# A change to a kernel

A Trainium2 kernel in raw Bass. Each change is traced through the code before it is run; then its result is given, and at the end why.

## The inputs

From the reference program:

~~~python
D_MODEL = 1024
BATCH = 1
SEQ = 256
DEPTH = 2
CHUNK = 64
HEAD_DIM = 64
N_SELF_HEADS = 12
N_DIFF_HEADS = 6
N_MEM_HEADS = 4
N_MEM = 256
SELF_WIDTH = N_SELF_HEADS * HEAD_DIM
MEM_WIDTH = N_MEM_HEADS * HEAD_DIM
IN_WIDTH = 3 * SELF_WIDTH + MEM_WIDTH
LEFT_CHUNKS = 8
BAND = (LEFT_CHUNKS + 1) * CHUNK
REL_CLIP = 128
N_REL = 2 * REL_CLIP + 1
Q_BLOCK = 128
D_FF = 2816
ROPE_THETA = 10000.0
EPS = 1e-6
NEG_INF = -1e30
N_MIXERS = 2
N_A_LAYERS = (DEPTH + 1) // 2
N_B_LAYERS = DEPTH // 2
DEPTH_2 = 1
N_MIXERS_2 = 3
N_LAYERS_A = len(range(0, DEPTH_2, N_MIXERS_2))
N_LAYERS_B = len(range(1, DEPTH_2, N_MIXERS_2))
N_LAYERS_C = len(range(2, DEPTH_2, N_MIXERS_2))
DEEPNORM_ALPHA = (2.0 * DEPTH_2) ** 0.25
DEEPNORM_BETA = (8.0 * DEPTH_2) ** -0.25
LN_EPS = 1e-5
A_HEADS = 8
A_HEAD_DIM = D_MODEL // A_HEADS
MOBA_BLOCK = 256
MOBA_TOPK = 3
MOBA_Q_CHUNK = 16
REL_BUCKETS = 32
REL_MAX_DIST = 128
B_GROUPS = 8
B_WIDTH = 2 * D_MODEL
B_CHUNK = 128
C_HEADS = 4
C_CHUNK = 64
def setup_inputs(seed=0):
    out = dict(first_inputs(seed))
    for name, value in second_inputs(seed + 1).items():
        if name != "x":
            out[name + "_2"] = value
    return out
def setup_inputs(seed=0):
    import zlib
    import numpy as np
    out = dict(_drawn_inputs(seed))
    spreads = {}
    factors = {'mem_norm': 6.696,
     'mem_q_norm': 8.0,
     'mem_k_norm': 8.0,
     'a_q_norm': 4.641,
     'a_k_norm': 6.18,
     'b_q_norm': 2.953,
     'b_k_norm': 2.827,
     'b_lambda_k1': 2.8,
     'b_lambda_k2': 2.752,
     'b_subln': 3.146,
     'moe_b_router_2': 2.833,
     'moe_b_gate_up_2': 8.0,
     'moe_b_down_2': 8.0}
    for name, (base, spread) in spreads.items():
        noise = np.random.default_rng([zlib.crc32(name.encode()), seed]).standard_normal(out[name].shape)
        drawn = base * np.exp(spread * noise) if base else spread * noise
        out[name] = __import__('jax').numpy.asarray(drawn.astype(out[name].dtype))
    for name, factor in factors.items():
        out[name] = (out[name] * factor).astype(out[name].dtype)
    return out
~~~

## The kernel

This version passes the check below. Parts that the changes do not touch are left out, as marked.

~~~python
from contextlib import ExitStack
import math
import numpy as np
import concourse.bass as bass
from concourse import mybir
F32 = mybir.dt.float32
F32R = mybir.dt.float32r
BF16 = mybir.dt.bfloat16
I32 = mybir.dt.int32
ALU = mybir.AluOpType
ACT = mybir.ActivationFunctionType
AX = mybir.AxisListType
P = 128
D = 1024
KT = D // P
# ... lines 16 to 22 left out
N_E = 32
# ... lines 24 to 38 left out
CH = 2048
RAW = 6
CUT = 3
# ... lines 42 to 50 left out
EXPERT_C = 6
SLOTS = 64
ROUNDS = S // SLOTS
EV = ROUNDS * N_E
QUADS = N_E // 4
ROUND_C = N_E * EXPERT_C
RING = 8
PAIRS = N_E // 2
PIECES = N_E - 3
GATHERS = N_E + 2
BIAS_STEP = 3
# ... lines 62 to 68 stand in the diff
def n_diff(groups, n):
    return sum(g["diff"] for g in groups[:n + 1])
def build(nc, a, out):
    with ExitStack() as ctx:
# ... lines 73 to 84 stand in the diff
        ident = sb("ident", [P, P])
        gcol = sb("gcol", [P, 80])
        grow = sb("grow", [P, P])
        qscale = sb("qscale", [P, 4])
        stat = sb("stat", [P, 16])
        bias_parts = sb("bias_parts", [96, 2 * D], BF16)
        tables = ExitStack()
        bt = sb("bt", [P, 1024], stack=tables)
        bc = bt[:, 0:512]
        tables.close()
        router_rows = ExitStack()
        wr = sb("wr", [P, KT, N_E], stack=router_rows)
        lg_row = sb("lg_row", [P, N_E], stack=router_rows)
        router_rows.close()
        h_rows = sb("h_rows", [P, 2, 512])
        before_experts = ExitStack()
# ... lines 101 to 111 left out
        before_experts.close()
# ... lines 113 to 122 left out
        late = ExitStack()
        down_bias = sb("down_bias", [N_E, D], stack=late)
        y_part = ExitStack()
        y_hi = sb("y_hi", [P, 512], F32R, y_part)
        y_part.close()
# ... lines 128 to 142 left out
        late.close()
        router_turned = ExitStack()
        centred_T = sb("centred_T", [P, TB, KT, P], stack=router_turned)
        router_turned.close()
        turned_rows = ExitStack()
        xT_hi = sb("xT_hi", [P, KT, S], F32R, turned_rows)
        xT_lo = sb("xT_lo", [P, KT, S], F32R, turned_rows)
        ffn = ExitStack()
# ... lines 151 to 156 left out
        ffn.close()
        att = ExitStack()
# ... lines 159 to 165 left out
        att.close()
        moe, first_gain, first_bias = ExitStack(), ExitStack(), ExitStack()
        kept_0 = sb("kept_0", [P, CH], stack=moe)
        ln0_gain = sb("ln0_gain", [P, D], stack=first_gain)
        first_gain.close()
        xs_even = sb("xs_even", [P, KT, 2, SLOTS], stack=moe)
        kept_1 = sb("kept_1", [P, CH], stack=moe)
        ln0_bias = sb("ln0_bias", [P, D], stack=first_bias)
        first_bias.close()
        xs_odd = sb("xs_odd", [P, KT, 2, SLOTS], stack=moe)
        late_raw = sb("late_raw", [P, 2, CH], stack=moe)
        kept_more = sb("kept_more", [P, 2, CH], stack=moe)
# ... lines 178 to 182 left out
        up_last = xs_odd[:].rearrange("p k e s -> p (k e s)")[:, 0:512]
        m_sig, m_u, m_u_last = gate_part, up_part, up_last
        ln1_gain, ln1_bias = kept_more[:, 0, 0:D], kept_more[:, 0, D:2 * D]
        halves_of = lambda t: t.rearrange("p (k n) -> p k n", k=2)
        kept = ([halves_of(kept_0[:])[:, 0], halves_of(kept_0[:])[:, 1], halves_of(kept_1[:])[:, 0], halves_of(kept_1[:])[:, 1]],
                [kept_more[:, k // 2, (k % 2) * D:(k % 2 + 1) * D] for k in range(4)])
# ... lines 189 to 194 stand in the diff
        ps = ctx.enter_context(nc.psum_tensor("ps", [P, 8, 512], F32))
        qk_flat = qkT[:].rearrange("p a b -> p (a b)")
        rel_rows = probT[:].rearrange("p a b c -> p (a b c)")
        strip = more_raw.rearrange("p (h w) -> p h w", h=8)
        strip_b = nat[:, 0, :].rearrange("p (h w) -> p h w", h=4)
        mem = prob[:].rearrange("p a b c -> p (a b c)").rearrange("p (b d) -> p b d", b=TB)
        ext = nc.dram_tensor("ext", (3, 12, 512), F32)
        raw_loaded = [sem(f"raw_loaded{i}") for i in range(RAW)]
        hi_made, lo_made, chunk_used = sem("hi_made"), sem("lo_made"), sem("chunk_used")
# ... lines 204 to 259 left out
        slot_loaded = [sem(f"slot_loaded{k}") for k in range(RING)]
        block = ctx.enter_context(nc.Block())
        c_ffn1 = lambda i: i * LAYER_C
        c_kv = lambda i: i * LAYER_C + FFN_C
        c_in = lambda i: c_kv(i) + KV_C
        c_out = lambda i: c_in(i) + IN_C
        c_ffn2 = lambda i: c_out(i) + OUT_C
        c_moba = 2 * LAYER_C
        c_moba_out = c_moba + MOBA_IN_C
# ... lines 269 to 278 stand in the diff
        strip_parts = [w[:, (c_out(0) + 2) % CUT, :].rearrange("p (h w) -> p h w", h=8) for w in (w_hi, w_lo)]
        T_FFN1, T_MEM, T_MIX, T_O, T_FFN2 = range(5)
        t_of = lambda i, which: 4 * i + which - (i == 0 and which == T_FFN2)
        t_moba, t_moe = 9, 10
        n_of = lambda i, which: 4 * i + (which if which < 3 else 3)
        normed_of = lambda i, which: 2 * i + which - T_MEM
# ... lines 285 to 323 left out
        def _(sp):
            def load_chunk(c, src, laps=0, shape=None):
                if not isinstance(laps, int) or c + LAP * laps >= RAW:
                    sp.wait_ge(lo_made, LAP * laps + (c - RAW + 1))
                dst = raw[:, c % RAW, :].rearrange("p (a n) -> p a n", a=shape)
                sp.dma_start(dst, src).then_inc(raw_loaded[c % RAW], 16)
            def ffn_chunks(c0, wg, wu, wd):
                gsrc = lambda w, j: w.rearrange("(k p) f -> p k f", p=P)[:, :, bass.ds(j * 256, 256)]
                dsrc = lambda j: wd.rearrange("(j k p) n -> j p k n", p=P, k=2)[j]
                dsl = lambda j: wd[bass.ds(j * 256, 256), :].rearrange("(k p) n -> p k n", p=P)
                if c0 == 0:
                    first = raw[:, 0, :].rearrange("p (a n) -> p a n", a=KT)
                    sp.dma_start(first[:, 0:4, :], gsrc(wg, 0)[:, 0:4, :]).then_inc(first_loaded, 16)
                    sp.dma_start(first[:, 4:8, :], gsrc(wg, 0)[:, 4:8, :]).then_inc(raw_loaded[0], 16)
# ... lines 338 to 363 left out
            def load_strips(n, dst, h0, heads):
                for h in range(heads):
                    src = bass.AP(ext, (n * 12 + h0 + h) * 512, [[1, P], [1, REL_W]])
                    sp.dma_start(dst[:, h, :], src).then_inc(strip_loaded, 16)
            tok = lambda t: t.rearrange("(b p) d -> p b d", p=P)
            rows = lambda v, n: bass.AP(v.tensor, v.offset, [[0, P], [1, n]])
# ... lines 370 to 406 left out
            product_chunks(c_moba, a["a_w_in_2"][0], range(2))
            store_rows(1, 8)
            load_strips(1, strip, 0, 8)
            product_chunks(c_moba + 4, a["a_w_in_2"][0], range(2, 6))
            product_chunks(c_moba_out, a["a_w_out_2"][0], range(2))
            def expert_chunk(part, e, j, t, laps=0):
# ... lines 413 to 424 stand in the diff
                    expert_chunk("gate_up", N_E - 1, j, t + j, laps)
                for j in range(2):
                    expert_chunk("down", N_E - 2, j, t + 4 + j, laps)
                own_rows = lambda j: a["moe_w_down_2"][0][N_E - 1, 512 * j:512 * (j + 1), :].rearrange("(p k) n -> p k n", k=4)
                sp.wait_ge(chunk_used, used_no(t + 6, laps) - RING)
                src, dst = own_rows(0), slots[(t + 6) % RING].rearrange("p (a n) -> p a n", a=4)
                sp.dma_start(dst[:, 0:2, :], src[:, 0:2, :]).then_inc(ahead_rows, 16)
                sp.dma_start(dst[:, 2:4, :], src[:, 2:4, :]).then_inc(slot_loaded[(t + 6) % RING], 16)
                sp.wait_ge(chunk_used, used_no(t + 7, laps) - RING)
                src, dst = own_rows(1), slots[(t + 7) % RING].rearrange("p (a n) -> p a n", a=4)
                sp.dma_start(dst[:, 0:2, :], src[:, 0:2, :]).then_inc(first_rows, 16)
# ... lines 436 to 448 stand in the diff
                sp.dma_start(halves_of(t[:]), whole_rows(0)[:, 2 * h:2 * h + 2, :]).then_inc(kept_loaded[0], 16)
            sp.wait_ge(lo_made, MOE_C0 - RAW + 2)
            expert_chunk("gate_up", 0, 0, 0)
            sp.wait_ge(scored, u_moba + 4)
            expert_chunk("gate_up", 0, 2, 2)
            expert_chunk("gate_up", 0, 3, 3)
            sp.wait_ge(lo_made, MOE_C0 - RAW + 4)
            expert_chunk("gate_up", 0, 1, 1)
            sp.wait_ge(o_made, u_moba + 4)
            sp.dma_start(ln0_gain[:], rows(a["ln_g_2"][0, 0], D)).then_inc(moe_loaded, 16)
            sp.dma_start(ln0_bias[:], rows(a["ln_b_2"][0, 0], D)).then_inc(moe_loaded, 16)
            sp.dma_start(masks[:], a["c_masks"]).then_inc(moe_loaded, 16)
            sp.dma_start(wr[:], a["moe_w_router_2"][0].rearrange("(k p) e -> p k e", p=P)).then_inc(moe_loaded, 16)
            sp.dma_start(lg_row[:], rows(a["moe_b_router_2"][0], N_E)).then_inc(moe_loaded, 16)
            sp.dma_start(kept_more[:].rearrange("p a (k n) -> p (a k) n", k=2), whole_rows(1)).then_inc(kept_loaded[1], 16)
# ... lines 464 to 473 stand in the diff
            sp.wait_ge(crowd_made, 1)
            more = sp.value_load(crowd_i[0:1, 0:1], min_val=0, max_val=ROUNDS - 1)
            for e in range(1, LOOP_S[0]):
                step_loads(e, e)
            with sp.Fori(0, LOOPS) as it:
                for s in LOOP_S:
# ... lines 480 to 482 left out
            def more_loads(r):
                laps = round_laps(r)
                for j in range(4):
                    expert_chunk("gate_up", 0, j, j, laps)
# ... lines 487 to 495 left out
            sp.wait_ge(chunk_used, ROUND_C * more + (MOE_C0 + KEPT_T[1] + 1))
# ... lines 497 to 547 left out
        def _(sc):
            def cut(c, laps=0):
                sc.wait_ge(raw_loaded[c % RAW], 16 * (c // RAW + 1) + 16 * laps)
                if c >= CUT:
                    sc.wait_ge(chunk_used, c + 1 + LAP * laps - CUT)
                sc.activation(w_hi[:, c % CUT, :], raw[:, c % RAW, :], ACT.Copy).then_inc(hi_made, 1)
# ... lines 554 to 616 left out
            def project(g0, c0, order, dst, heads_of=None, before_read=None, turned=()):
                for n, col in enumerate(order):
# ... lines 619 to 633 left out
                    sc.wait_ge(chunk_used, c + 2)
# ... lines 635 to 662 left out
            def attend(u0, groups, later_tiles=None, ending=None):
# ... lines 664 to 692 left out
                def remainder():
                    sc.wait_ge(ext_stored, 16)
                    if u0 == 0:
                        sc.wait_ge(heads_ready, 4)
                        sc.wait_ge(chunk_used, c_out(0))
# ... lines 698 to 795 left out
            for r, name, n in ((64, "mem_q_norm", 2), (66, "mem_k_norm", 2), (68, "a_q_norm", 1), (69, "a_k_norm", 1)):
                sc.dma_start(grow[r:r + n, :].rearrange("i (h d) -> i h d", h=2),
                             bass.AP(a[name].tensor, a[name].offset, [[HD, n], [0, 2], [1, HD]])).then_inc(rows_loaded, 16)
            sc.dma_start(grow[70:78, :], a["ln_b_2"][0, 0].rearrange("(k p) -> k p", p=P)).then_inc(rows_loaded, 16)
            sc.wait_ge(eps_made, 2)
            for i in range(2):
# ... lines 802 to 804 left out
                if i == 0:
# ... lines 806 to 808 left out
                    sc.activation(w_hi[:, 0, 0:CH // 2], raw[:, 0, 0:CH // 2], ACT.Copy).then_inc(first_hi, 1)
                    turn(0, gain0[T_FFN1], 0, range(1, 2))
                    sc.wait_ge(raw_loaded[0], 16)
                    sc.activation(w_hi[:, 0, CH // 2:CH], raw[:, 0, CH // 2:CH], ACT.Copy).then_inc(hi_made, 1)
# ... lines 813 to 821 left out
                sc.wait_ge(chunk_used, c_kv(i) + 2)
# ... lines 823 to 853 left out
            def read_gate(t, laps):
                sc.wait_ge(chunk_used, used_no(t, laps))
# ... lines 856 to 864 left out
            def outputs(e, par, t, laps, bank=2):
                sc.wait_ge(pickT_made, e + 1)
                sc.wait_ge(chunk_used, used_no(t, laps))
                sc.activation(y_hi[:], ps[:, bank, :], ACT.Identity, scale=slot_gate[:, par:par + 1]).then_inc(y_hi_made, 1)
            def step(base, s, laps):
                e, t = base + s, step_t(s)
# ... lines 871 to 877 stand in the diff
                gate_rows(e)
                turned_picks(e, 0)
                sc.wait_ge(m_act_made, e + 1)
                read_gate(t + 3, laps)
                gate_rows(e + 1, 0)
                sc.wait_ge(m_gu_made, e + 2)
                outputs(e, 0, t + 5, laps)
                sc.wait_ge(scattered, r + 1)
                turned_picks(e + 1, 1)
            def last_outputs(r):
                outputs(N_E * r + N_E - 1, 1, step_t(N_E - 2) + 7, round_laps(r), 0)
# ... lines 889 to 919 left out
        def _(ve):
            def cut(c, laps=0):
                ve.wait_ge(hi_made, c + 1 + LAP * laps)
                ve.tensor_tensor(w_lo[:, c % CUT, :], raw[:, c % RAW, :], w_hi[:, c % CUT, :].bitcast(F32),
                                 ALU.subtract).then_inc(lo_made, 1)
            def cut_half(c, h):
                cols = slice(h * CH // 2, (h + 1) * CH // 2)
                ve.wait_ge(hi_made, c + 1)
                ins = ve.tensor_tensor(w_lo[:, c % CUT, cols], raw[:, c % RAW, cols], w_hi[:, c % CUT, cols].bitcast(F32),
# ... lines 929 to 955 left out
            def ffn_step(g, c, slot, laps=0):
                by_block = lambda t: t.rearrange("p (f s) -> p f s", f=2)
                over = row_scale[:].unsqueeze(1).to_broadcast([P, 2, S])
                own = gated[:, slot, :]
                ve.wait_ge(chunk_used, c + 1 + LAP * laps)
                ve.tensor_tensor(by_block(own), by_block(ps[:, 2 * slot, :]), over, ALU.mult).then_inc(gate_scaled, 1)
                ve.wait_ge(sig_made, g + 1)
                ve.tensor_tensor(own, own, sig[:, slot, :], ALU.mult).then_inc(gated_made, 1)
                ve.wait_ge(gated_made, 2 * g + 1)
                ve.tensor_tensor(by_block(own), by_block(own), over, ALU.mult).then_inc(gated_made, 1)
                ve.wait_ge(gated_made, 2 * g + 2)
                ve.wait_ge(chunk_used, c + 2 + LAP * laps)
# ... lines 968 to 971 left out
            def ffn_phase(f, c0, others=(), last=None, first_tile=None):
# ... lines 973 to 997 left out
                for h in range(2):
                    if h and first_tile:
                        first_tile()
                    ve.wait_ge(*((down_half, 2 * f + 2), (chunk_used, c0 + FFN_C))[h])
# ... lines 1002 to 1004 left out
            def project(g0, c0, n_groups, add=None, heads_of=None, stats=None, before_heads=None, before_second=None,
                        after_cuts=None, outs_before=0, bank0=4, first_tile=None):
                for n in range(n_groups):
# ... lines 1008 to 1029 left out
                    if n == n_groups - 1:
                        for b in range(TB):
                            if b and first_tile:
                                first_tile()
                            ve.wait_ge(*((out_half, outs_before + 1), (chunk_used, c + 2))[b])
# ... lines 1035 to 1042 left out
                    ve.wait_ge(chunk_used, c + 2)
# ... lines 1044 to 1053 left out
            def head_norms(i, n):
                def step(ins):
                    ins.then_inc(head_step, 1)
                    head_steps[0] += 1
# ... lines 1058 to 1086 left out
                if i == 1 and n > 1:
# ... lines 1088 to 1101 left out
                    h0, h1 = slice(0, HD // 2), slice(HD // 2, HD)
# ... lines 1103 to 1106 left out
            def attend(u0, groups):
# ... lines 1108 to 1115 left out
                def follow(n):
# ... lines 1117 to 1126 left out
                    if g["diff"]:
                        m, keys = n_diff(groups, n), slice(0, g["nk"] * P)
# ... lines 1129 to 1140 left out
                def outputs(n):
                    g, u, p = groups[n], u0 + n, (u0 + n) % 2
                    k, dv = g["n"], g["dv"]
                    if turned_out:
                        ve.wait_ge(o_hi, s0 + n + 1)
                        src = ps[:, 6 + p, 0:k * dv].rearrange("p (t q) -> p t q", q=P)
                        ve.tensor_tensor(turned_outputs(xT_lo, u, g), src, turned_outputs(xT_hi, u, g).bitcast(F32),
                                         ALU.subtract).then_inc(o_made, 1)
                        return
                    ve.wait_ge(pv_done, u + 1)
                    dst = nat[:, g["b"], g["o"]:g["o"] + k * dv]
                    src = ps[:, 6 + p, 0:k * dv]
                    if g["diff"]:
                        ve.tensor_copy(dst, src).then_inc(o_made, 1)
                    else:
                        ve.tensor_tensor(heads(dst, k), heads(src, k),
                                         soft[:, p, 8:12].unsqueeze(2).to_broadcast([P, k, dv]), ALU.mult).then_inc(o_made, 1)
# ... lines 1158 to 1167 left out
                def remainder():
# ... lines 1169 to 1174 left out
                    for n in range(len(groups) + 1):
# ... lines 1176 to 1179 left out
                        if n:
                            outputs(n - 1)
# ... lines 1182 to 1185 left out
                def moba_values():
                    outputs(0)
                    follow(2)
                    lead(3)
                    outputs(1)
                    follow(3)
                    outputs(2)
                    outputs(3)
# ... lines 1194 to 1207 left out
            def first_layer_norm(b):
# ... lines 1209 to 1213 left out
                def centre(b):
                    ve.wait_ge(moe_loaded, MOE_LOADS)
                    for h in range(2):
                        cols = slice(512 * h, 512 * (h + 1))
# ... lines 1218 to 1224 left out
            def norm_rows(b, h):
                ve.wait_ge(rstd_made, TB * 8 + b + 1)
                ve.wait_ge(rows_turned, 2 * b + h + 1)
                cols = slice(512 * h, 512 * (h + 1))
                ve.scalar_tensor_tensor(out=x[:, b, cols], in0=x[:, b, cols], scalar=stat[:, 6 + b:7 + b],
                                        in1=ln0_bias[:, cols], op0=ALU.mult, op1=ALU.add).then_inc(rows_normed, 1)
            def last_layer_norm(more):
# ... lines 1232 to 1255 left out
                for h in range(2):
                    cols = slice(512 * h, 512 * (h + 1))
# ... lines 1258 to 1278 left out
            def step(ins):
                ins.then_inc(trig_step, 1)
                t[0] += 1
                ve.wait_ge(trig_step, t[0])
# ... lines 1283 to 1320 left out
            for i in range(2):
                kind = ("rel", "diff")[i]
                if i == 0:
                    turn(0, gain0[T_FFN1], 0, range(1))
                    ve.wait_ge(first_hi, 1)
                    ve.tensor_tensor(w_lo[:, 0, 0:CH // 2], raw[:, 0, 0:CH // 2], w_hi[:, 0, 0:CH // 2].bitcast(F32),
# ... lines 1327 to 1329 left out
                    ve.tensor_tensor(w_lo[:, 0, CH // 2:CH], raw[:, 0, CH // 2:CH], w_hi[:, 0, CH // 2:CH].bitcast(F32),
# ... lines 1331 to 1360 left out
                own = (t_of(i, T_FFN2), gain0[T_FFN2] + 8 * i, 4 - 4 * i)
                project(g_out(i), c_out(i), 2, add=1.0, outs_before=i, bank0=4 * i, first_tile=lambda: turn(*own, range(1)))
                turn(*own, range(1, 2))
                cut_half(c_ffn2(i) + 1, 1)
                turn(*own, range(2, 4))
# ... lines 1366 to 1380 left out
            def picks(par, e):
                slots = iota_row[:, 0:SLOTS].unsqueeze(1).to_broadcast([P, 2, SLOTS])
                for b in range(TB):
                    ins = ve.tensor_tensor(pick[:, par, b, :].rearrange("p (e s) -> p e s", e=2), slots,
                                           place[:, b, bass.ds(e, 2)].unsqueeze(2).to_broadcast([P, 2, SLOTS]),
                                           ALU.is_equal)
                ins.then_inc(picked, 1)
            def bias_rows(e_in_round):
                ve.tensor_tensor(sel[:], ones[0:96, 0:SLOTS].unsqueeze(1).to_broadcast([96, 4, SLOTS]),
                                 onehot96[:, bass.ds(e_in_round, 4)].unsqueeze(2).to_broadcast([96, 4, SLOTS]),
# ... lines 1391 to 1422 left out
            def quad_gates(e):
                ve.tensor_copy(quad_gate[:], gate[:, :, bass.ds(e, 4)]).then_inc(quad_gates_made, 1)
            def gathered_rows(n, bank, pair, k0, blocks):
                ve.wait_ge(gathered, n + 1)
                ve.tensor_copy(xs[pair % 2][:, k0:k0 + blocks].rearrange("p k e s -> p (k e s)"),
                               ps[:, bank, 0:2 * SLOTS * blocks]).then_inc(xs_made, 1)
            def read_up(t, laps, to=up_part):
                ve.wait_ge(chunk_used, used_no(t, laps))
# ... lines 1431 to 1441 left out
            def outputs(e, par, bank=2):
                ve.wait_ge(y_hi_made, e + 1)
                ve.scalar_tensor_tensor(out=y_lo[:], in0=ps[:, bank, :],
                                        scalar=slot_gate[:, par:par + 1], in1=y_hi[:].bitcast(F32),
                                        op0=ALU.mult, op1=ALU.subtract).then_inc(y_lo_made, 1)
# ... lines 1447 to 1465 left out
            def first_step(r):
                n, g = N_E * r, GATHERS * r
                if not isinstance(r, int):
                    ve.wait_ge(pickT_turned, n)
                if not isinstance(r, int):
                    bias_rows(0)
                picks(0, n)
                if isinstance(r, int):
                    crowds()
                for j in range(4):
                    if j == 2 and isinstance(r, int):
# ... lines 1477 to 1480 left out
                if isinstance(r, int):
                    later_places()
                if isinstance(r, int):
                    gates()
                quad_gates(n)
                if not isinstance(r, int):
                    gathered_rows(g + 4, 3, 1, 0, 4)
            def step(base, e0, s, laps, r, gathers_here=False):
                e = base + s
                read_up(step_t(s) - 1, laps)
                activations(e)
                if gathers_here:
                    gathered_rows(4, 3, 1, 0, 4)
                if s % 2 and s < PIECES:
                    ve.wait_ge(pickT_turned, e + 1)
                    picks(((s + 3) // 2) % 2, e + 3)
                if s % 4 == 3:
                    quad_gates(e + 1)
                if s < PIECES:
                    gathered_rows(e + 2 * r + 5, 3, (s + 3) // 2, 4 * ((s + 3) % 2), 4)
                if s % 4 == 2:
                    bias_rows(e0 + s + 2)
                outputs(e, s % 2)
            def last_two(r):
                e, t, laps = N_E * r + N_E - 2, step_t(N_E - 2), round_laps(r)
# ... lines 1506 to 1509 left out
                outputs(e, 0)
# ... lines 1511 to 1518 left out
            def another_round(r):
                outputs(N_E * r - 1, 1, 0)
# ... lines 1521 to 1534 left out
            outputs(N_E * more + N_E - 1, 1, 0)
            last_layer_norm(more)
        @block.tensor
        def _(pe):
# ... lines 1539 to 1578 left out
            def ffn_in(c, bank, laps=0):
                pe.wait_ge(lo_made, c + 1 + LAP * laps)
                s = c % CUT
                for f in range(2):
                    for k in range(KT):
                        w = slice(k * 256 + f * P, k * 256 + (f + 1) * P)
                        ins = three(ps[:, bank, f * S:(f + 1) * S], w_hi[:, s, w], w_lo[:, s, w],
                                    xT_hi[:, k, :], xT_lo[:, k, :], k == 0, k == KT - 1)
                ins.then_inc(chunk_used, 1)
            def ffn_in_by_tiles(c, bank, t, rest):
                pe.wait_ge(*((lo_made, c + 1) if t else (first_lo, 1)))
                s = c % CUT
                for k in range(KT):
# ... lines 1592 to 1596 left out
                    for f in range(2):
                        o = ps[:, bank, f * S:(f + 1) * S]
                        w = slice(k * 256 + f * P, k * 256 + (f + 1) * P)
# ... lines 1600 to 1603 left out
                ins.then_inc(chunk_used, 1)
            def ffn_out(c, slot, g, first=False, last=False, laps=0, x_ahead=None):
                pe.wait_ge(act_lo, g + 1)
                pe.wait_ge(lo_made, c + 1 + LAP * laps)
                s = c % CUT
                def rows(b, k, h):
                    l = slice(k * S + b * P, k * S + (b + 1) * P)
                    w = slice(k * D + h * 512, k * D + (h + 1) * 512)
                    return three(ps[:, 4 + 2 * b + h, :], a_hi[:, slot, l], a_lo[:, slot, l],
                                 w_hi[:, s, w], w_lo[:, s, w], first and k == 0, last and k == 1)
                if not last:
# ... lines 1615 to 1617 left out
                    ins.then_inc(chunk_used, 1)
# ... lines 1619 to 1629 left out
                rows(1, 1, 1).then_inc(chunk_used, 1)
            def ffn_phase(f, c0, t, ahead=None, rest=None, x_ahead=None):
# ... lines 1632 to 1635 left out
                def step(slot, c, laps, first, g):
                    if not first:
                        pe.wait_ge(act_made, g - 1)
                    ffn_in(c, 2 * slot, laps)
                    ffn_in(c + 1, 2 * slot + 1, laps)
                    ffn_out(c + 2, 1 - slot, g - 1, first=first, laps=laps)
# ... lines 1642 to 1650 left out
            def out_rows(g0, c0, n, h, b, ks=range(4)):
                g, c = g0 + n, c0 + 2 * n + h
                pe.wait_ge(lo_made, c + 1)
                s = c % CUT
                for k in ks:
                    kk = 4 * h + k
                    w = slice(k * 512, (k + 1) * 512)
                    l = slice(b * P, (b + 1) * P)
# ... lines 1659 to 1661 left out
            def project_out(g0, c0, u0, n_groups, done, x_ahead=None):
# ... lines 1663 to 1666 left out
                out_rows(g0, c0, 0, 1, 0).then_inc(chunk_used, 1)
                for h in range(2):
# ... lines 1669 to 1677 left out
                    ins.then_inc(chunk_used, 1)
            def turned_rows(n, h, t, rest):
                g, c = g_moba + n, c_moba + 2 * n + h
                pe.wait_ge(lo_made, c + 1)
                s, bank = c % CUT, 4 + 2 * (g % 2)
                by_block = [(k, m) for k in range(4) for m in range(4)]
                by_tile = [(k, m) for m in range(4) for k in range(4)]
                for k, m in by_block if n == 0 and h == 0 else by_tile:
# ... lines 1686 to 1691 left out
                    w = slice(k * 512 + m * P, k * 512 + (m + 1) * P)
# ... lines 1693 to 1696 left out
                ins.then_inc(chunk_used, 1)
# ... lines 1698 to 1705 left out
            def project(g0, c0, n_groups, t, between=None, bank0=4, half=False, x_ahead=None, first=0):
                for n in range(first, n_groups):
# ... lines 1708 to 1710 left out
                    for h in range(2):
                        c = c0 + 2 * n + h
                        pe.wait_ge(lo_made, c + 1)
                        s = c % CUT
                        for b in range(TB):
                            for k in range(4):
# ... lines 1717 to 1721 left out
                                w = slice(k * 512, (k + 1) * 512)
                                l = slice(b * P, (b + 1) * P)
# ... lines 1724 to 1727 left out
                        ins.then_inc(chunk_used, 1)
# ... lines 1729 to 1746 left out
            def attend(u0, groups, kind, w):
                turned_out, s0 = not groups[-1]["diff"], 8 if u0 == u_moba else 0
                def scores(n):
# ... lines 1750 to 1765 left out
                    for pair in ((0, 1), (2, 3)):
                        for h in pair:
                            qt, kt, half = g["qk"][h]
                            rows = slice(0, P) if half is None else slice(half * HD, (half + 1) * HD)
                            ins = pe.matmul(at(h), qkT[rows, qt, q0:q0 + P], qkT[rows, kt, 0:nk], start=True,
                                            stop=not g["bias"])
                        for h in pair:
                            if g["bias"]:
# ... lines 1774 to 1781 left out
                                else:
                                    row = strip[:, h0 + h, m0:m0 + nk] if h0 < 8 else strip_b[:, h, m0:m0 + nk]
                                    ins = pe.matmul(at(h), flip[:], row, start=False, stop=True)
                    ins.then_inc(scored, 1)
                def values(n):
# ... lines 1787 to 1795 left out
                    for h in range(g["n"]):
                        row = 2 * h if g["diff"] else h
                        for k in range(g["nk"]):
                            col = (h * g["nk"] + k) * P
                            ins = pe.transpose(ps[:, 4 + col // 512, col % 512:col % 512 + P],
                                               prob[:, p, row, k * P:(k + 1) * P], ident[:])
                    ins.then_inc(probT_turned, 1)
                def outputs(n):
                    g, u, p = groups[n], u0 + n, (u0 + n) % 2
                    pe.wait_ge(probT_made, u + 1)
                    if n >= 2:
                        pe.wait_ge(o_made, u - 1)
                    where, v0 = g["v"]
                    v = kvm if where == "kvm" else pr_view(kind)
                    dv = g["dv"]
                    if turned_out:
                        side = P // dv
                        for t in range(g["n"] // side):
                            for k in range(g["nk"]):
                                for j in range(side):
                                    h = side * t + j
                                    col = (h * g["nk"] + k) * P
                                    ins = pe.matmul(ps[j * dv:(j + 1) * dv, 6 + p, t * P:(t + 1) * P],
                                                    v[:, k, v0 + h * dv:v0 + (h + 1) * dv],
                                                    probT[:].rearrange("p a b c -> p (a b c)")[:, col:col + P],
                                                    start=k == 0, stop=k == g["nk"] - 1)
                        ins.then_inc(pv_done, 1)
                        return
                    for h in range(g["n"]):
                        for k in range(g["nk"]):
                            col = (h * g["nk"] + k) * P
                            ins = pe.matmul(ps[:, 6 + p, h * dv:(h + 1) * dv],
                                            probT[:].rearrange("p a b c -> p (a b c)")[:, col:col + P],
                                            v[:, k, v0 + h * dv:v0 + (h + 1) * dv], start=k == 0,
                                            stop=k == g["nk"] - 1)
                    ins.then_inc(pv_done, 1)
# ... lines 1832 to 1837 left out
                def first_rows_out(b, ks=range(4)):
# ... lines 1839 to 1842 left out
                    if b == 0 and ks[-1] == 3:
                        ins.then_inc(chunk_used, 1)
                def remainder(later_tiles=None, first_block=None):
                    for n in range(len(groups)):
# ... lines 1847 to 1863 left out
                        outputs(n)
# ... lines 1865 to 1873 left out
                def moba_values():
                    values(1)
                    pe.wait_ge(proj_read, last)
                    outputs(0)
                    scores(3)
                    outputs(1)
                    values(2)
                    first_rows_out(1)
                    outputs(2)
# ... lines 1883 to 1885 left out
                    outputs(3)
# ... lines 1887 to 1969 left out
            project(g_moba, c_moba, 6, t_moba, between, first=4)
# ... lines 1971 to 2007 left out
            pe.wait_ge(masks_cut, 1)
            counts = ps[:, 3, 0:3 * N_E]
            pe.matmul(counts[:, 0:N_E], before_bf, chosen[:, 0, :], start=True, stop=True)
            pe.matmul(counts[:, N_E:2 * N_E], ones_bf, chosen[:, 0, :], start=True, stop=False)
            pe.matmul(counts[:, N_E:2 * N_E], before_bf, chosen[:, 1, :], start=False, stop=True)
            pe.matmul(counts[:, 2 * N_E:3 * N_E], ones_bf, chosen[:, 0, :], start=True, stop=False)
# ... lines 2014 to 2021 stand in the diff
                ins.then_inc(gathered, 1)
            def scatter(last=None):
                for y in (y_hi, y_lo):
                    if last is not None:
                        pe.wait_ge((y_lo_made, y_hi_made)[y is y_hi], last)
                    for b in range(TB):
                        for h in range(2):
                            ins = pe.matmul(ps[:, 4 + 2 * b + h, :], pickT[halves[h], b * P:(b + 1) * P], y[halves[h], :],
                                            start=False, stop=False, skip_group_check=True)
                            if last is not None and y is y_lo:
                                ins.then_inc(last_scattered, 1)
                return ins
            def bias(bank, col, s):
                for h in range(2):
# ... lines 2036 to 2042 stand in the diff
                            w = slots[t % RING][:, k * CH + bank * D + h * 512:k * CH + bank * D + (h + 1) * 512]
                            ins = pe.matmul(ps[halves[h], bank, :], left(2 * j + k), w, start=False,
                                            stop=j == 3 and k == 1)
                ins.then_inc(chunk_used, 1)
            own = lambda i: m_u.rearrange("p (t h s) -> p t h s", t=4, h=2)[:, i % 4, i // 4, :]
            last_own = lambda i: m_u_last.rearrange("p (t h s) -> p t h s", t=4, h=2)[:, i % 4, i // 4, :]
            def down_rows(t, j, laps, r, in_parts=False, own=own, bank=2, in_halves=False):
                if t in KEPT_T:
                    pe.wait_ge(kept_loaded[j], (32, 16)[j])
                elif in_halves:
                    pe.wait_ge(ahead_rows, 16 * (r + 1))
                elif not in_parts:
                    pe.wait_ge(slot_loaded[t % RING], loaded_no(t, laps, r))
                for k in range(4):
                    if in_halves and k == 2:
                        pe.wait_ge(slot_loaded[t % RING], loaded_no(t, laps, r))
                    if in_parts and k in (0, 2):
                        pe.wait_ge((first_rows, third_row)[k // 2], 16 * (r + 1))
                    elif in_parts and k == 3:
                        pe.wait_ge(slot_loaded[t % RING], loaded_no(t, laps, r))
                    row = kept[j][k] if t in KEPT_T else slots[t % RING][:, k * D:(k + 1) * D]
                    for h in range(2):
                        ins = pe.matmul(ps[halves[h], bank, :], own(4 * j + k), row[:, h * 512:(h + 1) * 512],
                                        start=j == 0 and k == 0, stop=j == 1 and k == 3)
                ins.then_inc(chunk_used, 1)
# ... lines 2068 to 2072 left out
            def turn_picks(base4, s):
                pe.wait_ge(quad_gates_made, base4 + s // 4 + 1)
                for b in range(TB):
                    own = pick[:, (s // 2) % 2, b, SLOTS * (s % 2):SLOTS * (s % 2 + 1)]
                    for half in halves:
                        pe.matmul(ps[half, 3, b * P:(b + 1) * P], own, ident[:], start=True, stop=True)
                for half in halves:
                    for b in range(TB):
                        own = pick[:, (s // 2) % 2, b, SLOTS * (s % 2):SLOTS * (s % 2 + 1)]
                        ins = pe.matmul(ps[half, 3, S:S + 1], own, quad_gate[:, b, s % 4:s % 4 + 1],
                                        start=b == 0, stop=b == 1)
                ins.then_inc(pickT_turned, 1)
            def first_step(r):
                g, left = GATHERS * r, lambda i: xs[0][:, i, 0, :]
                pe.wait_ge(sel_made, QUADS * r + 1)
                bias(0, 0, 0)
                bias(1, D, 0)
                if isinstance(r, int):
# ... lines 2091 to 2093 left out
                if isinstance(r, int):
                    pe.wait_ge(crowd_made, 1)
                gather(3, 0, 2, 2)
                if isinstance(r, int):
                    residual(1, 0)
                for j in range(4):
                    pe.wait_ge(xs_made, g + j + 1)
                    gate_up_rows(left, j, j, 0, r)
                    if j < 2:
                        if isinstance(r, int):
                            pe.wait_ge(rows_normed, 4)
                        gather(2 + j, 0, 4 + 2 * j, 2)
                    if j == 2 and not isinstance(r, int):
# ... lines 2107 to 2122 left out
            def step(base, base4, s, laps, r, down_bias_here=False, gather_here=False, residuals_here=False):
                e, t = base + s, step_t(s)
                left = lambda i: xs[((s + 1) // 2) % 2][:, i, (s + 1) % 2, :]
                pe.wait_ge(xs_made, e + 2 * r + (4 if gather_here else 5))
                pe.wait_ge(gate_read, e + 1)
                turn_rows(gate_part, 3)
                pe.wait_ge(up_read, e + 1)
                turn_rows(up_part, 2)
                if s % 4 == 3:
# ... lines 2132 to 2143 stand in the diff
                        gather(3, 1, 0, 4)
                if gather_here:
                    pe.wait_ge(xs_made, 5)
                if s < PIECES:
                    pe.wait_ge(picked, 2 * base4 + (s + 3) // 2 + 1)
                    pe.wait_ge(pickT_made, e + 1)
                    gather(3, (s + 3) // 2, 4 * ((s + 3) % 2), 4)
                if down_bias_here:
# ... lines 2152 to 2158 stand in the diff
                if residuals_here:
                    residual(0, 1)
                    residual(1, 1)
                pe.wait_ge(y_lo_made, e + 1)
                scatter()
            def last_two(r):
                e, s, t, laps = N_E * r + N_E - 2, N_E - 2, step_t(N_E - 2), 0
                left = lambda i: xs[((s + 1) // 2) % 2][:, i, (s + 1) % 2, :]
# ... lines 2167 to 2172 left out
                gate_up_rows(left, t, 0, laps, r)
                pe.wait_ge(m_g_made, e + 1)
                turn_picks(QUADS * r, s)
                for j in range(1, 4):
                    gate_up_rows(left, t + j, j, laps, r)
                pe.wait_ge(pickT_made, e + 1)
                turn_picks(QUADS * r, s + 1)
                pe.wait_ge(m_act_made, e + 1)
                down_rows(t + 4, 0, laps, r)
# ... lines 2182 to 2185 left out
                down_rows(t + 5, 1, laps, r)
                pe.wait_ge(m_act_made, e + 2)
                down_rows(t + 6, 0, laps, r, own=last_own, bank=0, in_halves=True)
                pe.wait_ge(y_lo_made, e + 1)
                scatter().then_inc(scattered, 1)
                down_rows(t + 7, 1, laps, r, True, last_own, 0)
                scatter(last=e + 2)
            def first_round():
                for s in range(LOOP_S[0]):
# ... lines 2195 to 2208 stand in the diff
            first_step(0)
            more = pe.value_load(crowd_i[0:1, 0:1], min_val=0, max_val=ROUNDS - 1)
            first_round()
            with pe.If(more > 0):
                with pe.Fori(1, more + 1) as r:
                    another_round(r)
NAMES = ["x", "mem", "positions", "ffn1_norm", "ffn1_w_gate", "ffn1_w_up", "ffn1_w_down", "mix_norm", "mem_norm",
# ... lines 2216 to 2218 left out
         "ln_g_2", "ln_b_2", "moe_w_router_2", "moe_b_router_2", "moe_w_gate_up_2", "moe_b_gate_up_2",
# ... lines 2220 to 2257 left out
~~~

## The check

Each version is built for the chip and then run in the instruction-level simulator with its race detector on. The run must end, and the outputs must be finite and agree with the reference within bounds. A version can fail by a data race, a semaphore race, a deadlock, NaN or inf, wrong values, a read of memory that it has not written, or a refusal by the build. The simulator fills memory that was never written with NaN and refuses most reads of bytes that still belong to an earlier tile.

## Change 1, to the kernel above

~~~diff
--- before.py
+++ after.py
@@ -62,7 +62,7 @@
 KEPT_E = N_E - 3
 LOOP_S = range(5, 9)
 LOOPS = (N_E - 8) // 4
-KEPT_T = (4 + EXPERT_C * KEPT_E + 1, 4 + EXPERT_C * KEPT_E + 2)
+KEPT_T = (4 + EXPERT_C * KEPT_E + 2, 4 + EXPERT_C * KEPT_E + 3)
 REL_W = 256
 def is_key(kind, tile):
     return tile >= 8 if kind == "moba" else 6 <= tile < 12 or tile >= 14
@@ -73,12 +73,13 @@
         sem = lambda name: ctx.enter_context(nc.semaphore(name))
         def sb(name, shape, dt=F32, stack=ctx):
             return stack.enter_context(nc.sbuf_tensor("sb_" + name, shape, dt))
-        raw = sb("raw", [P, RAW, CH])
         cuts = ExitStack()
+        sb("below_cuts", [P, RAW, CH], stack=cuts)
         w_hi = sb("w_hi", [P, CUT, CH], F32R, cuts)
         w_lo = sb("w_lo", [P, CUT, CH], F32R, cuts)
         cuts.close()
-        w_free = sb("w_free", [P, 2 * CUT, CH])
+        ring_space = sb("ring_space", [P, RAW + 2 * CUT, CH])
+        raw, w_free = ring_space[:, 0:RAW, :], ring_space[:, RAW:RAW + 2 * CUT, :]
         x = sb("x", [P, TB, D])
         nat_more = sb("nat_more", [P, 2, CH])
         nat, more_raw = nat_more[:, 0, :].rearrange("p (b d) -> p b d", b=TB), nat_more[:, 1, :]
@@ -189,6 +190,8 @@
         slots = [t.rearrange("p a n -> p (a n)") for t in (
             raw[:, 0:2, :], raw[:, 2:4, :], late_raw[:], nat_more[:], raw[:, 4:6, :], w_free[:, 0:2, :], w_free[:, 2:4, :],
             w_free[:, 4:6, :])]
+        slot_pairs = {k: ring_space[:, 4 * k:4 * k + 4, :].rearrange("p a n -> p (a n)") for k in range(3)}
+        pair_at = {0: 0, 4: 1, 6: 2}
         moe.close()
         turned_rows.close()
         halves = (slice(0, SLOTS), slice(SLOTS, P))
@@ -269,10 +272,12 @@
         round_laps = lambda r: (ROUND_C // RING) * r
         step_t = lambda s: 4 + EXPERT_C * s
         used_no = lambda t, laps: MOE_C0 + t + 1 + RING * laps
-        def loaded_no(t, laps, r):
-            left_out = [k for k in KEPT_T if k % RING == t % RING]
-            n = t // RING + 1 - len([k for k in left_out if k < t]) + laps
-            return 16 * n + 16 * (ROUND_C // RING - len(left_out)) * r
+        def alone(t):
+            return t % 2 == 0 or t % RING == 3 or t < RING or (t - 4) % EXPERT_C in (2, 3) or t >= step_t(N_E - 2)
+        def loaded_no(t, quads, r):
+            own = [k for k in range(t % RING, ROUND_C, RING) if alone(k) and k not in KEPT_T]
+            in_quad = 3 if t % 2 == 0 or t % RING == 3 else 1
+            return 16 * len([k for k in own if k <= t]) + 16 * in_quad * quads + 16 * (len(own) - (t % RING == 5)) * r
         g_kv, g_in, g_out = (lambda i: 8 * i), (lambda i: 8 * i + 1), (lambda i: 8 * i + 6)
         g_moba, g_moba_out = 16, 22
         u_layer, u_moba = (lambda i: 8 * i), 16
@@ -413,12 +418,20 @@
                 if part == "down":
                     src = a["moe_w_down_2"][0][bass.ds(e, 1), 512 * j:512 * (j + 1), :].rearrange("e (p k) n -> p (e k) n", p=P)
                 else:
-                    src = a["moe_w_gate_up_2"][0][bass.ds(e, 1), 256 * j:256 * (j + 1), :].rearrange(
-                        "e (p k) n -> p (e k) n", p=P)
+                    src = a["moe_w_gate_up_2"][0][bass.ds(e, 1), 512 * (j // 2):512 * (j // 2 + 1), :].rearrange(
+                        "e (p q k) n -> p q (e k) n", p=P, q=2)[:, j % 2]
                 if t >= RING or not isinstance(laps, int):
                     sp.wait_ge(chunk_used, used_no(t, laps) - RING)
                 dst = slots[t % RING].rearrange("p (a n) -> p a n", a=4 if part == "down" else 2)
                 sp.dma_start(dst, src).then_inc(slot_loaded[t % RING], 16)
+            def gate_up_pair(e, j, t, laps=0):
+                if t % RING not in pair_at:
+                    expert_chunk("gate_up", e, j, t, laps)
+                    expert_chunk("gate_up", e, j + 1, t + 1, laps)
+                    return
+                src = a["moe_w_gate_up_2"][0][bass.ds(e, 1), 256 * j:256 * (j + 2), :].rearrange("e (p k) n -> p (e k n)", p=P)
+                sp.wait_ge(chunk_used, used_no(t + 1, laps) - RING)
+                sp.dma_start(slot_pairs[pair_at[t % RING]], src).then_inc(slot_loaded[t % RING], 16)
             def last_loads(laps=0):
                 t = step_t(N_E - 2)
                 for j in range(4):
@@ -436,13 +449,13 @@
                 sp.dma_start(dst[:, 2:3, :], src[:, 2:3, :]).then_inc(third_row, 16)
                 sp.dma_start(dst[:, 3:4, :], src[:, 3:4, :]).then_inc(slot_loaded[(t + 7) % RING], 16)
             def step_loads(e, s, laps=0, first=0):
+                t = step_t(s)
                 if first == 0:
-                    expert_chunk("gate_up", e + 1, 0, step_t(s), laps)
+                    gate_up_pair(e + 1, 0, t, laps)
                     for j in range(2):
-                        if step_t(s) + 1 + j not in KEPT_T:
-                            expert_chunk("down", e, j, step_t(s) + 1 + j, laps)
-                for j in range(max(1, first), 4):
-                    expert_chunk("gate_up", e + 1, j, step_t(s) + 2 + j, laps)
+                        if t + 2 + j not in KEPT_T:
+                            expert_chunk("down", e, j, t + 2 + j, laps)
+                gate_up_pair(e + 1, 2, t + 4, laps)
             whole_rows = lambda j: a["moe_w_down_2"][0][KEPT_E, 512 * j:512 * (j + 1), :].rearrange("(p k) n -> p k n", k=4)
             sp.wait_ge(chunk_used, c_moba)
             for h, t in enumerate((kept_0, kept_1)):
@@ -464,10 +477,10 @@
             sp.wait_ge(lo_made, MOE_C0)
             expert_chunk("gate_up", 1, 0, 4)
             sp.wait_ge(chunk_used, MOE_C0 - 1)
-            expert_chunk("down", 0, 0, 5)
+            expert_chunk("gate_up", 1, 1, 5)
             sp.wait_ge(chunk_used, MOE_C0)
-            expert_chunk("down", 0, 1, 6)
-            expert_chunk("gate_up", 1, 1, 7)
+            expert_chunk("down", 0, 0, 6)
+            expert_chunk("down", 0, 1, 7)
             sp.wait_ge(logits_done, 1)
             sp.dma_start(down_bias[:], a["moe_b_down_2"][0]).then_inc(down_bias_loaded, 16)
             step_loads(0, 0, first=2)
@@ -871,7 +884,7 @@
                 read_gate(t - 1, laps)
                 gate_rows(e)
                 turned_picks(e, s % 2)
-                outputs(e, s % 2, t + 2, laps)
+                outputs(e, s % 2, t + 3, laps)
             def last_two(r):
                 e, t, laps = N_E * r + N_E - 2, step_t(N_E - 2), round_laps(r)
                 read_gate(t - 1, laps)
@@ -2014,8 +2027,8 @@
             pe.matmul(counts[:, 2 * N_E:3 * N_E], ones_bf, chosen[:, 1, :], start=False, stop=True).then_inc(crowd_done, 1)
             def gather(bank, pair, k0, blocks):
                 for m in range(blocks):
-                    j, odd = divmod(k0 + m, 2)
-                    w = slice(2 * j * P + odd, 2 * (j + 1) * P, 2)
+                    j, row = divmod(k0 + m, 4)
+                    w = slice(4 * j * P + row, 4 * (j + 1) * P, 4)
                     for b in range(TB):
                         ins = pe.matmul(ps[:, bank, 2 * SLOTS * m:2 * SLOTS * (m + 1)], x[:, b, w], pick[:, pair % 2, b, :],
                                         start=b == 0, stop=b == 1)
@@ -2036,7 +2049,8 @@
                     pe.matmul(ps[halves[h], bank, :], sel[:, s % 4, :],
                               bias_parts[:, col + 512 * h:col + 512 * (h + 1)], start=True, stop=False)
             def gate_up_rows(left, t, j, laps, r):
-                pe.wait_ge(slot_loaded[t % RING], loaded_no(t, laps, r))
+                if alone(t) and (t != 5 or isinstance(r, int)):
+                    pe.wait_ge(slot_loaded[t % RING], loaded_no(t, laps, r))
                 for k in range(2):
                     for bank in range(2):
                         for h in range(2):
@@ -2132,12 +2146,13 @@
                     pe.wait_ge(sel_made, base4 + (s + 1) // 4 + 1)
                 bias(0, 0, s + 1)
                 bias(1, D, s + 1)
-                gate_up_rows(left, t, 0, laps, r)
+                for j in range(2):
+                    gate_up_rows(left, t + j, j, laps, r)
                 pe.wait_ge(m_g_made, e + 1)
                 turn_picks(base4, s)
                 pe.wait_ge(m_act_made, e + 1)
                 for j in range(2):
-                    down_rows(t + 1 + j, j, laps, r)
+                    down_rows(t + 2 + j, j, laps, r)
                     if gather_here and j == 0:
                         pe.wait_ge(picked, 2)
                         pe.wait_ge(pickT_made, 1)
@@ -2152,7 +2167,7 @@
                     pe.wait_ge(pickT_made, e + 1)
                     pe.wait_ge(xs_made, e + 2 * r + 6)
                     turn_gates()
-                for j in range(1, 4):
+                for j in range(2, 4):
                     gate_up_rows(left, t + 2 + j, j, laps, r)
                 if down_bias_here:
                     add_down_bias()
@@ -2195,14 +2210,14 @@
                     step(0, 0, s, 0, 0, s == BIAS_STEP, s == 0, s == 0)
                 with pe.Fori(0, LOOPS) as it:
                     for s in LOOP_S:
-                        step(4 * it, it, s, 3 * it, 0)
+                        step(4 * it, it, s, it, 0)
                 step(0, 0, N_E - 3, 0, 0)
                 last_two(0)
             def another_round(r):
                 first_step(r)
                 with pe.Fori(0, N_E // 8 - 1) as it:
                     for s in range(8):
-                        step(N_E * r + 8 * it, QUADS * r + 2 * it, s, 6 * it, r)
+                        step(N_E * r + 8 * it, QUADS * r + 2 * it, s, 2 * it, r)
                 for s in range(N_E - 8, N_E - 2):
                     step(N_E * r, QUADS * r, s, 0, r)
                 last_two(r)
~~~

### Trace

1. Hunks in order.
 - `KEPT_T` moves from 179, 180 to 180, 181.
 - `raw` and `w_free` become views of one `ring_space`; a `below_cuts` pad precedes `w_hi`/`w_lo`.
 - `slot_pairs` and `pair_at` are new names.
 - `alone(t)` is new; `loaded_no` counts only loads that increment a slot's own semaphore and takes quads instead of laps.
 - `expert_chunk` gate_up rows become four per partition; `gate_up_pair` fills two slots with one DMA and one increment.
 - `step_loads` reorders to gate_up 0, 1, then down at t+2, t+3, then gate_up 2, 3.
 - The first loads of chunks 5, 6, 7 are reordered.
 - ScalarE `outputs` waits for t+3.
 - `gather` takes every fourth column of `x`.
 - PE `gate_up_rows` may skip its wait; PE `step` follows the new order; the loops pass `it` and `2 * it`.

2. Memory. Did `raw` or `w_hi` move relative to each other? Before: `raw` 6 rows of CH, then `w_hi` (3) and `w_lo` (3), with `w_free` (6) over those. After: `below_cuts` 6, `w_hi` at rows 6 to 8, `w_lo` at 9 to 11, `cuts.close()`, then `ring_space` of 12 rows from the same base. `raw` is rows 0 to 5 and `w_free` rows 6 to 11. Every address and the total are unchanged. `below_cuts` is never read. Both names are now access patterns, sliced and rearranged the way `nat` already is.

3. Are paired slots adjacent? Slots 0, 1 are ring rows 0 to 3; slot 4 is `raw[:, 4:6, :]`, rows 4, 5; slot 5 is `w_free[:, 0:2, :]`, rows 6, 7; slots 6, 7 are rows 8 to 11. `slot_pairs` takes rows 4k to 4k+3, so `pair_at = {0: 0, 4: 1, 6: 2}` matches exactly. Slots 2 and 3 are `late_raw` and `nat_more`, absent from `pair_at`, and fall to two `expert_chunk` calls.

4. Weight layout against `gather`. The pair source `"e (p k) n -> p (e k n)"` over 512 rows gives partition p rows 4p to 4p+3; the first slot holds k = 0, 1 and the second k = 2, 3. The single form `"e (p q k) n -> p q (e k) n"` with `[:, j % 2]` gives row 4p + 2(j%2) + k, the same. PE multiplies by `left(2 * j + k)`. In `gather`, index i = 2j+k gives `divmod(i, 4)` = (j//2, 2(j%2)+k), so the column is 512(j//2) + 4p + 2(j%2) + k. They agree. The last slice runs 515 to 1023 in steps of 4: 128 columns, in bounds. Each partition's run is 8192 floats, 32 KiB, into an equal-shaped contiguous destination, and the one merged outer dim `e` has size 1.

5. Which chunks lack their own increment? Pairs start at t = 4+6s and at t+4, both even. Their odd partners have (t-4)%6 in {1, 5}, and the one in slot 3 is loaded singly. `alone` is false just for odd t ≥ 8, slot 1, 5 or 7, (t-4)%6 in {1, 5}, t < 184. Chunks 0 to 7 are single in round 0, chunk 5 included; 184 to 191 come from `last_loads`, all single. The sets agree.

6. Counts, first trips. Chunk 5: own = [5, ...], value 16, one load. Chunk 8 is the pair from `step_loads(0, 0, first=2)`: slot 0 holds 0 and 8, value 32, two increments. Chunk 9 has no wait, but PE waited for chunk 8's full 16 earlier in its own stream, and a DMA's full increment means all its data landed, as the Trainium skill's DMA page states. Chunk 13 (down, slot 5): 32, loads 5 and 13.

7. Middle trip. A quad is 24 chunks. Slot 4 at t = 36: entries 4, 12, 20, 28, 36 give 80; with `it` = 1 it is chunk 60, 80 + 48 = 128, eight loads. Slot 5 at t = 37: 5, 13, 37 give 48; with `it` = 1 chunk 61 gives 64, four loads. Slots 1 and 7 likewise have one single load in 24 (25 after 1; 31 after 7), so `in_quad` = 1 is right.

8. Last trip, s = 29, t = 178: gate_up 178, 179; kept 180, 181; gate_up 182, 183. `own` drops 180 and 181, so 188 and 189 count without them. `down_rows(t + 2 + j, j, ...)` meets `KEPT_T` with the right `kept_loaded[j]`. The final-gain wait uses `KEPT_T[1]`, the second kept chunk, as needed.

9. Later rounds. There `step_loads` at s = 0 would load 4, 5 as a pair, so chunk 5 has no increment of its own; PE skips it by `t != 5 or isinstance(r, int)`. Slot 5 then gains len(own)-1 a round: round r before chunk t totals (len-1)r + 1 plus (entries ≤ t) - 1, equal to `loaded_no`. With `it` ≥ 1 and s = 0, the traced t = 5 stands for chunk 53 or 101, a pair partner, so skipping is right there too. The middle of `more_loads` is left out; only its first four loads are printed.

10. Can a pair overwrite a slot still in use, or mix increments? `sp.wait_ge(chunk_used, used_no(t + 1, laps) - RING)` for t = 8 is MOE_C0 + 2, so chunks 0 and 1 are consumed. PE raises `chunk_used` in chunk order, so both halves are free, and no later increment can enter a slot's wait before its present chunk is used. SP's laps stay ring laps, since its calls still use `used_no`.

11. First reordered loads. Chunk 5 into slot 5 (`w_hi` rows) still sits behind `chunk_used` MOE_C0 - 1, and 6, 7 behind MOE_C0, the same waits per slot as before. PE consumes 4, 5 as gate_up and 6, 7 as down, matching.

12. Does PE need more of `xs` earlier? Step s now runs j = 1 before the down rows, using blocks 2, 3. Step 0 waits for `xs_made` 4, all of pair 0. Step 1 waits for 6: four first gathers plus both halves of pair 1. Step s in general waits s + 5, which covers the half gathered in step s-1. Banks 0 and 1 are already free, because `gate_read` and `up_read` are waited on before `bias`.

13. Evacuation and deadlock. Bank 2's down group ends at t+3; ScalarE `outputs(e, s % 2, t + 3, laps)` waits for just that. Its `turned_picks`, which PE needs for `pickT_made`, comes earlier in its stream, so no circle closes. `read_gate(t - 1)` and VectorE's `read_up(step_t(s) - 1)` still name the last gate_up chunk, step_t(s-1)+5. SP loads in chunk order, each behind a chunk eight or seven earlier, and PE consumes in that order.

14. Weighing. No fault was found. The riskiest new access is PE's read of a pair's second slot with no wait of its own; the wait on chunk t in the same stream, with `alone` matching `pair_at` exactly, closes it. What remains is the left-out lines of `more_loads` and the builder's handling of the merged size-1 dim. The forecast is a pass.

Verdict before the run: it passes the check (chance of passing: 87 in 100).

### Result

The version passed the check.

## Why change 1 passed

A near version read memory that it had not written, or went out of bounds:

~~~text
RuntimeError: Attempt to read data for sbuf tensor sb_raw (id: 7) accessed memory that's potentially conflicting with
  - sb_ring_space (line 75, 
~~~

From that version to this one:

~~~diff
--- before.py
+++ after.py
@@ -74,13 +74,11 @@
         def sb(name, shape, dt=F32, stack=ctx):
             return stack.enter_context(nc.sbuf_tensor("sb_" + name, shape, dt))
-        ring_stack = ExitStack()
-        ring_space = sb("ring_space", [P, 2 * RAW, CH], stack=ring_stack)
-        ring_stack.close()
-        raw = sb("raw", [P, RAW, CH])
         cuts = ExitStack()
+        sb("below_cuts", [P, RAW, CH], stack=cuts)
         w_hi = sb("w_hi", [P, CUT, CH], F32R, cuts)
         w_lo = sb("w_lo", [P, CUT, CH], F32R, cuts)
         cuts.close()
-        w_free = sb("w_free", [P, 2 * CUT, CH])
+        ring_space = sb("ring_space", [P, RAW + 2 * CUT, CH])
+        raw, w_free = ring_space[:, 0:RAW, :], ring_space[:, RAW:RAW + 2 * CUT, :]
         x = sb("x", [P, TB, D])
         nat_more = sb("nat_more", [P, 2, CH])
~~~

The likeliest break was naming. `gate_up_pair` writes two slots through `slot_pairs`, while PE reads them through `slots`, built from `raw` and `w_free`. The line that keeps this right is `raw, w_free = ring_space[:, 0:RAW, :], ring_space[:, RAW:RAW + 2 * CUT, :]`. Both views belong to one tensor, so a pair written by one DMA is read under the same tensor.

The near version allocated `ring_space` on `ring_stack`, closed it, and then allocated `raw` as a separate tensor over the same bytes, with `w_free` another one. Its message refuses a read of `sb_raw` as conflicting with `sb_ring_space`. The likely pair is a slot-0 or slot-1 weight read by PE after a pair DMA; the printed part of the message names no instruction. The deciding rule comes from the check and the message: most reads of bytes that still belong to another tensor are refused, even at the right address.

`below_cuts` only reserves the lower rows and is never accessed. `w_hi` and `w_lo` still overlap `ring_space`, but their bytes are rewritten as slots 5 to 7 before they are read there.

The counting also holds: `alone` is false just for the odd halves of pairs, and PE has already waited for the even half's full 16. Chunk 5 of later rounds, for which `alone` is true, is skipped by the test `t != 5 or isinstance(r, int)`.

On a chip. No chip run of this version is shown, and a pass in the simulator leaves that open.

The trace in hindsight. Steps 2 and 3 came nearest: views at unchanged addresses, `pair_at` matching them. Neither states the ownership rule that the near version broke, so the main risk closes only in part; steps 5 to 9 close the counting, and their numbers recount correctly.

Step 13 is false in "SP loads in chunk order, each behind a chunk eight or seven earlier": the first loads go 0, 2, 3, 1, the kept chunks 180 and 181 are loaded before chunk 4, and chunks 0 to 4 carry no such wait in round 0.

Rested on left-out lines: step 8's final-gain load, step 9's `more_loads`, step 10's SP loop calls, the gather of blocks 0 and 1 in step 12, step 13's `turned_picks`. The result settles the doubts of step 14, `more_loads` only as far as further rounds ran.

To carry over. When a change writes through a wider view spanning several older buffers, check that writer and reader use views of one allocation; most reads under one tensor of bytes last written under another that overlaps it are refused by this checker, even at equal addresses.
